# A change to a kernel

A Trainium2 kernel in Tile for eight cores. Each change is traced through the code before it is run; then its result is given, and at the end why.

## The inputs

From the reference program:

~~~python
D_MODEL = 1024
BATCH = 1
SEQ = 512
DEPTH = 1
HEAD_DIM = 64
N_HEADS_MOBA = 8
N_HEADS_SB = 8
WIDTH_MOBA = N_HEADS_MOBA * HEAD_DIM
WIDTH_SB = N_HEADS_SB * HEAD_DIM
MOBA_BLOCK = 256
MOBA_TOPK = 3
MOBA_Q_CHUNK = 16
SB_Q_BLOCK = 128
REL_BUCKETS = 32
REL_MAX_DIST = 128
NORM_EPS = 1e-6
NEG_INF = -1e30
PROJ_SPLITS = [WIDTH_MOBA] * 4 + [WIDTH_SB] * 4 + [D_MODEL] * 2
IN_WIDTH = sum(PROJ_SPLITS)
SPLIT_POINTS = [int(c) for c in np.cumsum(PROJ_SPLITS)[:-1]]
kernel_name = "hybrid_moba_stickbreaking_block"
_drawn_inputs = setup_float32
def setup_float32(seed: int = 0) -> dict:
    key = jax.random.key(0)
    ks = jax.random.split(key, 10)
    f32 = jnp.float32
    x = jax.random.normal(ks[0], (BATCH, SEQ, D_MODEL), f32)
    norm_w = 1.0 + 0.02 * jax.random.normal(ks[1], (DEPTH, D_MODEL), f32)
    w_in = jax.random.normal(ks[2], (DEPTH, D_MODEL, IN_WIDTH), f32) * D_MODEL ** -0.5
    merge_gate_b = 0.01 * jax.random.normal(ks[3], (DEPTH, 2 * D_MODEL), f32)
    q_norm_w = 1.0 + 0.02 * jax.random.normal(ks[4], (DEPTH, HEAD_DIM), f32)
    k_norm_w = 1.0 + 0.02 * jax.random.normal(ks[5], (DEPTH, HEAD_DIM), f32)
    rel_bias = 0.2 * jax.random.normal(ks[6], (N_HEADS_MOBA, REL_BUCKETS), f32)
    w_up_moba = jax.random.normal(ks[7], (DEPTH, WIDTH_MOBA, D_MODEL), f32) * WIDTH_MOBA ** -0.5
    w_up_sb = jax.random.normal(ks[8], (DEPTH, WIDTH_SB, D_MODEL), f32) * WIDTH_SB ** -0.5
    w_out = jax.random.normal(ks[9], (DEPTH, D_MODEL, D_MODEL), f32) * D_MODEL ** -0.5
    return {"x": x, "norm_w": norm_w, "w_in": w_in, "merge_gate_b": merge_gate_b,
            "q_norm_w": q_norm_w, "k_norm_w": k_norm_w, "rel_bias": rel_bias,
            "w_up_moba": w_up_moba, "w_up_sb": w_up_sb, "w_out": w_out}
def setup_float32(seed=0):
    import zlib
    import numpy as np
    out = dict(_drawn_inputs(seed))
    spreads = {}
    factors = {'norm_w': 7.659,
     'merge_gate_b': 42.633,
     'q_norm_w': 8.0,
     'k_norm_w': 8.0,
     'rel_bias': 6.823}
    for name, (base, spread) in spreads.items():
        noise = np.random.default_rng([zlib.crc32(name.encode()), seed]).standard_normal(out[name].shape)
        drawn = base * np.exp(spread * noise) if base else spread * noise
        out[name] = __import__('jax').numpy.asarray(drawn.astype(out[name].dtype))
    for name, factor in factors.items():
        out[name] = (out[name] * factor).astype(out[name].dtype)
    return out
def setup_inputs():
    return {k: jnp.asarray(v).astype(jnp.bfloat16) for k, v in setup_float32(0).items()}
~~~

## The kernel

This version passes the check below.

~~~python
import math
import ml_dtypes
import numpy as np
import concourse.bass as bass
from concourse import mybir
from concourse.libnrt import PhysicalAddress, get_dma_mask_from_physical, logical_to_physical_core_id
BF = mybir.dt.bfloat16
F32 = mybir.dt.float32
F32R = mybir.dt.float32r
A = mybir.AluOpType
AF = mybir.ActivationFunctionType
AX = mybir.AxisListType
NEG = -1e30
EPS = 1e-6
GROUPS = [list(range(8))]
NW = 384
def input_shard_spec():
    return {"rel_bias": (("core_a", "core_b", "hbm"), None)}
def _bucket(n):
    if n < 16:
        return max(n, 0)
    v = 16 + int(np.float32(np.log(np.float32(n) / np.float32(16.0))) / np.float32(math.log(8.0)) * np.float32(16))
    return min(v, 31)
def _onehot():
    oh = np.zeros((33, NW), np.float32)
    for m in range(NW):
        dist = 255 - m
        oh[32 if dist < 0 else _bucket(dist), m] = 1.0
    return oh.astype(ml_dtypes.bfloat16)
def kernel(tc, ins, outs):
    nc = tc.nc
    V, S, G, T = nc.vector, nc.scalar, nc.gpsimd, nc.tensor
    nc.scalar.preload_act_table_set("natural_log_exp_and_others")
    oh_dram = nc.inline_tensor(_onehot(), name="onehot_buckets")
    with (
        tc.sbuf_pool(name="sb", bufs=1) as sb,
        tc.psum_pool(name="ps", bufs=8) as pp,
        tc.tile_pool(name="dr", bufs=1, space=bass.MemoryType.DRAM) as dr,
    ):
        def ps(name, dt=F32, n=512):
            return pp.tile([128, n], dt, name=name, tag="b")
        def st(shape, dt, name):
            return sb.tile(shape, dt, name=name)
        x0 = ins["x"][0]
        nw8 = st([8, 128], BF, "nw8")
        rbc = st([128, 1], BF, "rbc")
        qkn = st([128, 1], BF, "qkn")
        c31 = st([128, 1], F32, "c31")
        rb = st([33, 1], BF, "rb")
        xT = st([128, 8, 512], BF, "xT")
        wqk, wv, wz = (st([128, 8, 2, 64], BF, n) for n in ("wqk", "wv", "wz"))
        wqkb = st([128, 8, 128], BF, "wqkb")
        wg = st([128, 8, 256], BF, "wg")
        oh = st([33, NW], BF, "oh")
        gsm = st([128, 2], BF, "gsm")
        row = st([1, NW], BF, "row")
        xmy = st([128, 4, 128], BF, "xmy")
        wup = st([128, 8, 1024], BF, "wup")
        wout = [st([128, 8, 256], BF, f"wout{c}") for c in range(4)]
        hT = st([128, 256], BF, "hT")
        win = ins["w_in"][0].rearrange("(t p) (s c) -> p t s c", p=128, c=512)
        wing = ins["w_in"][0].rearrange("(t p) (s c) -> p t s c", p=128, c=1024)
        ident = st([128, 128], BF, "ident")
        warm = st([128, 512], BF, "warm")
        ones = st([128, 128], BF, "ones")
        blkr = st([128, 128], F32R, "blkr")
        epsr = st([128, 128], F32R, "epsr")
        flip = st([128, 128], BF, "flip")
        smask = st([128, 256], BF, "smask")
        nincl = st([128, 128], F32R, "nincl")
        nones = st([128, 128], F32R, "nones")
        qm, km, qs, ks = (st([128, 512], F32R, n) for n in ("qm", "km", "qs", "ks"))
        vv = st([128, 4, 128], BF, "vv")
        xr = st([128, 8, 512], F32R, "xr")
        xsq = st([128, 8, 512], BF, "xsq")
        wqkr = st([128, 8, 128], F32R, "wqkr")
        xb = st([128, 8, 512], BF, "xb")
        xh = st([128, 8, 512], BF, "xh")
        nwf = st([128, 8], F32, "nwf")
        og = [st([128, 8, 256], BF, f"og{c}") for c in range(2)]
        qknf = st([128, 1], F32, "qknf")
        nwb = st([128, 8], BF, "nwb")
        R = st([128, 512], F32, "R")
        mcol = st([128, 4], F32R, "mcol")
        identr = st([128, 128], F32R, "identr")
        rcol = st([128, 4], F32, "rcol")
        sq = st([128, 512], F32R, "sq")
        rq = st([128, 512], F32, "rq")
        HS = [slice(0, 256), slice(256, 512)]
        QT = [slice(i * 128, (i + 1) * 128) for i in range(4)]
        def scale_w(eng, dst, src, k0, k1):
            n = dst.shape[2]
            eng.tensor_tensor(dst[:, k0:k1, :], src[:, k0:k1].rearrange("p t g c -> p t (g c)"),
                              nwb[:, k0:k1].unsqueeze(2).broadcast_to([128, k1 - k0, n]), op=A.mult)
        E = mybir.EngineType
        with tc.manual_schedule(engines={E.SP, E.PE, E.DVE, E.Activation, E.Pool}):
            nc.sync.dma_start_transpose(out=xT[:, 0:4, :], in_=x0[:, 0:512])
            pid = nc.sync.partition_id()
            nc.sync.dma_start_transpose(out=xT[:, 4:8, :], in_=x0[:, 512:1024])
            V.memset(rbc[:], 0.0)
            S.dma_start(out=nw8[:], in_=ins["norm_w"][0].rearrange("(t p) -> t p", p=128))
            def load_w(eng, p, w, s0, s1):
                for g, s in enumerate((s0, s1)):
                    eng.dma_start(out=w[:, :, g] if len(w.shape) == 4 else w[:, :, g * 64:(g + 1) * 64],
                                  in_=win[:, :, s, bass.ds(p * 64, 64)])
            rbd = ins["rel_bias"][:, :]
            S.dma_start(out=rbc[0:32, :], in_=rbd.rearrange("o r -> r o"))
            gpid = nc.gpsimd.partition_id()
            apid = nc.scalar.partition_id()
            def load_g(eng, p, w, g, s):
                eng.dma_start(out=w[:, :, g] if len(w.shape) == 4 else w[:, :, g * 64:(g + 1) * 64],
                              in_=win[:, :, s, bass.ds(p * 64, 64)])
            load_g(G, gpid, wqk, 0, 0)
            load_g(S, apid, wqk, 1, 1)
            V.memset(warm[:], 0.0)
            S.dma_start(out=oh[:], in_=oh_dram[:, :])
            load_w(nc.sync, pid, wv, 2, 6)
            load_w(nc.sync, pid, wz, 3, 7)
            G.memset(ident[:], 0.0)
            G.affine_select(out=ident[:], in_=ident[:], compare_op=A.not_equal, fill=1.0, base=0,
                            pattern=[[-1, 128]], channel_multiplier=1)
            load_w(G, gpid, wqkb, 4, 5)
            V.memset(rb[:], NEG)
            V.memset(ones[:], 1.0)
            V.memset(blkr[:].bitcast(F32), 0.0)
            V.memset(blkr[0:64, 0:64].bitcast(F32), 1.0 / 64)
            V.memset(blkr[64:128, 64:128].bitcast(F32), 1.0 / 64)
            V.memset(nones[:].bitcast(F32), -1.0)
            V.memset(smask[:], 0.0)
            for z in (qm, km, qs, ks):
                V.memset(z[64:128, :].bitcast(F32), 0.0)
            V.tensor_copy(identr[:], ident[:])
            V.tensor_scalar(epsr[:], ident[:], EPS, None, op0=A.mult)
            def mk_xb(k):
                V.tensor_scalar(xb[:, k, :], xT[:, k, :], nwf[:, k:k + 1], None, op0=A.mult)
            p_w = ps("p_w")
            def warmup(n, p_w=p_w):
                for _ in range(n):
                    T.matmul(p_w[:], lhsT=warm[:, 0:128], rhs=warm[:], start=True, stop=True)
            warmup(9)
            p_s = pp.tile([128, 8], BF, name="p_s", tag="b")
            T.transpose(p_s[:], nw8[:], ident[0:8, 0:8])
            V.tensor_copy(xr[:, 0, :], xT[:, 0, :])
            V.tensor_copy(nwb[:], p_s[:])
            V.tensor_copy(nwf[:], p_s[:])
            V.tensor_scalar(rb[0:32, :], rbc[0:32, :], 8.0, None, op0=A.mult)
            V.tensor_copy(xr[:, 1, :], xT[:, 1, :])
            G.tensor_copy(xr[:, 2, :], xT[:, 2, :])
            G.tensor_copy(xr[:, 3, :], xT[:, 3, :])
            warmup(2)
            p_r0 = ps("p_r0")
            T.matmul(p_r0[0:1, 0:NW], lhsT=rb[:], rhs=oh[:], start=True, stop=True)
            def bias_row2():
                rd = row[:]
                nc.sync.dma_start(out=rbc[64:65, :], in_=rbd[:, 31:32])
                nc.sync.dma_start(out=rbc[96:97, :], in_=rbd[:, 31:32])
                nc.sync.dma_start(out=qkn[0:64, :], in_=ins["q_norm_w"].rearrange("o r -> r o"))
                nc.sync.dma_start(out=qkn[64:128, :], in_=ins["k_norm_w"].rearrange("o r -> r o"))
                nc.sync.dma_start(out=hT[:], in_=bass.AP(rd.tensor, rd.offset, [list(rd.ap[0]), [1, 128], [1, 256]]))
            wov = ins["w_out"][0].rearrange("(t p) d -> p t d", p=128)
            def load_out(c, t0=0, t1=8):
                nc.sync.dma_start(out=wout[c][:, t0:t1, :], in_=wov[:, t0:t1, c * 256:(c + 1) * 256])
            def late_loads():
                bias_row2()
                for g in range(2):
                    nc.sync.dma_start(out=wg[:, :, g * 128:(g + 1) * 128],
                                      in_=wing[:, :, 4 + g, bass.ds(pid * 128, 128)])
                mgb = ins["merge_gate_b"].rearrange("o (g d) -> (o g) d", g=2)
                nc.sync.dma_start(out=gsm[:], in_=mgb[:, bass.ds(pid * 128, 128)].rearrange("g p -> p g"))
                for h in range(2):
                    nc.sync.dma_start(out=xmy[h * 64:(h + 1) * 64],
                                      in_=x0[bass.ds(pid * 64, 64), :].rearrange("p (c h f) -> p c h f", h=2, f=128)[:, :, h])
                nc.sync.dma_start(out=wup[0:64], in_=ins["w_up_moba"][0].rearrange("(h p) d -> p h d", p=64))
                nc.sync.dma_start(out=wup[64:128], in_=ins["w_up_sb"][0].rearrange("(h p) d -> p h d", p=64))
                load_out(0)
                load_out(1)
            p_qk, p_sc = ps("p_qk"), ps("p_sc")
            def mm(p, w, rhs, k, lo=0):
                T.matmul(p[:], lhsT=w[:, k, lo:lo + 128], rhs=rhs[:, k, :], start=(k == 0), stop=(k == 7))
            def mm_sc(k):
                if k == 0:
                    T.matmul(p_sc[:, 0:4], lhsT=warm[:, 0:128], rhs=warm[:, 0:4], start=True, stop=False)
                for t in range(4):
                    T.matmul(p_sc[:, t:t + 1], lhsT=xsq[:, k, QT[t]], rhs=ones[:, 0:1], start=False, stop=False)
                if k == 6:
                    T.matmul(p_sc[:, 0:4], lhsT=warm[:, 0:128], rhs=warm[:, 0:4], start=False, stop=True)
            for k in range(6):
                S.activation(xsq[:, k, :], xT[:, k, :], AF.Square)
                if k == 3:
                    S.copy(row[:], p_r0[0:1, 0:NW])
            mm_sc(0)
            mm_sc(1)
            for k in range(0, 8, 2):
                scale_w(V, wqkr, wqk, k, k + 2)
            G.memset(qm[64:65, 256:512].bitcast(F32), 1.0)
            G.memset(qm[96:97, 384:512].bitcast(F32), 1.0)
            for k in range(4, 6):
                V.tensor_copy(xr[:, k, :], xT[:, k, :])
            for k in range(6, 8):
                G.tensor_copy(xr[:, k, :], xT[:, k, :])
            G.memset(flip[:], 0.0)
            G.affine_select(out=flip[:], in_=flip[:], compare_op=A.not_equal, fill=1.0, base=-127,
                            pattern=[[1, 128]], channel_multiplier=1)
            for c in range(2):
                m = smask[:, c * 128:(c + 1) * 128]
                G.affine_select(out=m, in_=m, compare_op=A.is_gt, fill=NEG, base=0,
                                pattern=[[1, 128]], channel_multiplier=-1)
            G.memset(nincl[:].bitcast(F32), -1.0)
            G.affine_select(out=nincl[:].bitcast(F32), in_=nincl[:].bitcast(F32), compare_op=A.is_ge, fill=0.0,
                            base=0, pattern=[[-1, 128]], channel_multiplier=1)
            for k in (7, 6):
                V.tensor_tensor(xsq[:, k, :], xT[:, k, :], xT[:, k, :], op=A.mult)
            for k in range(8):
                mm_sc(k) if k not in (0,1,6) else None
            mm_sc(6)
            late_loads()
            for k in range(2):
                mk_xb(k)
            V.tensor_scalar(mcol[:], p_sc[:, 0:4], 1.0 / 1024, EPS, op0=A.mult, op1=A.add)
            for k in range(2, 8):
                mk_xb(k)
            V.tensor_copy(qknf[:], qkn[:])
            for k in range(8):
                T.matmul(p_qk[:], lhsT=wqk[:, k].rearrange("p g c -> p (g c)"), rhs=xb[:, k, :], start=(k == 0), stop=(k == 7))
            for h in range(2):
                S.activation(sq[:, HS[h]], p_qk[:, HS[h]], AF.Square)
            V.tensor_scalar(c31[64:128, :], rbc[64:128, :], 8.0, None, op0=A.mult)
            V.tensor_scalar(km[64:65, 0:128], ones[64:65, :], c31[64:65, :], None, op0=A.mult)
            V.tensor_scalar(km[96:97, 128:256], ones[96:97, :], c31[96:97, :], None, op0=A.mult)
            p_qkb = ps("p_qkb")
            mrow = [mcol[:, t:t + 1].broadcast_to([128, 128]) for t in range(4)]
            for k in range(2):
                mm(p_qkb, wqkb, xb, k)
            p_mse = ps("p_mse")
            p_ms = [ps("p_ms0"), ps("p_ms1")]
            for t in range(4):
                T.matmul(p_mse[:, QT[t]], lhsT=mrow[t], rhs=identr[:], start=True, stop=True)
            S.activation(R[:], p_mse[:], AF.Ln)
            S.activation(rcol[:], mcol[:].bitcast(F32), AF.Ln)
            S.activation(R[:], R[:], AF.Exp, scale=-0.5)
            mm(p_qkb, wqkb, xb, 2)
            mm(p_qkb, wqkb, xb, 3)
            for h in range(2):
                T.matmul(p_ms[h][:, 0:256], lhsT=blkr[:], rhs=sq[:, HS[h]], start=True, stop=False)
                for t in range(2):
                    T.matmul(p_ms[h][:, QT[t]], lhsT=mrow[2 * h + t], rhs=epsr[:], start=False, stop=(t == 1))
            for k in range(4, 8):
                mm(p_qkb, wqkb, xb, k)
            for h in range(2):
                S.activation(rq[:, HS[h]], p_ms[h][:, 0:256], AF.Ln)
            for h in range(2):
                S.activation(rq[:, HS[h]], rq[:, HS[h]], AF.Exp, scale=-0.5)
            S.activation(rcol[:], rcol[:], AF.Exp, scale=-0.5)
            S.preload_act_table_set("softplus")
            V.scalar_tensor_tensor(qs[0:64, :], in0=p_qkb[0:64, :], scalar=0.125, in1=R[0:64, :],
                                   op0=A.mult, op1=A.mult)
            V.tensor_tensor(ks[0:64, :], p_qkb[64:128, :], R[64:128, :], op=A.mult)
            for h in range(2):
                V.scalar_tensor_tensor(qm[0:64, HS[h]], in0=p_qk[0:64, HS[h]], scalar=qknf[0:64, :],
                                       in1=rq[0:64, HS[h]], op0=A.mult, op1=A.mult)
                V.scalar_tensor_tensor(km[0:64, HS[h]], in0=p_qk[64:128, HS[h]], scalar=qknf[64:128, :],
                                       in1=rq[64:128, HS[h]], op0=A.mult, op1=A.mult)
            for k in range(8):
                G.tensor_tensor(xh[:, k, :], xb[:, k, :], R[:], op=A.mult)
            for c in range(2):
                G.memset(og[c][:], 0.0)
            p_v = ps("p_v")
            def mm_v(t):
                for k in range(8):
                    T.matmul(p_v[:, QT[t]], lhsT=xb[:, k, QT[t]], rhs=wv[:, k].rearrange("p g c -> p (g c)"),
                             start=(k == 0), stop=(k == 7))
            p_z = ps("p_z")
            def mm_z(k0, k1):
                for k in range(k0, k1):
                    T.matmul(p_z[:], lhsT=wz[:, k].rearrange("p g c -> p (g c)"), rhs=xb[:, k, :],
                             start=(k == 0), stop=(k == 7))
            mm_z(0, 6)
            zB, sA, zC, zA, sB, sC = (ps(n) for n in ("zB", "sA", "zC", "zA", "sB", "sC"))
            sreg = [sA[:, 0:128], sA[:, 128:384], sB[:, 0:384], sC[:, 0:512]]
            T.matmul(zB[:, 128:512], lhsT=ks[:, QT[1]], rhs=qs[:, 128:512], start=True, stop=False)
            T.matmul(zB[:, 0:128], lhsT=ks[:, QT[3]], rhs=qs[:, 384:512], start=False, stop=False)
            T.matmul(zB[:, 0:256], lhsT=ident[:], rhs=smask[:, 0:256], start=False, stop=True)
            T.matmul(zC[:, 0:256], lhsT=ks[:, QT[2]], rhs=qs[:, 256:512], start=True, stop=False)
            T.matmul(zC[:, 0:128], lhsT=ident[:], rhs=smask[:, 0:128], start=False, stop=True)
            T.matmul(zA[:], lhsT=ks[:, QT[0]], rhs=qs[:], start=True, stop=False)
            T.matmul(zA[:, 0:128], lhsT=ident[:], rhs=smask[:, 0:128], start=False, stop=True)
            zreg = {"B": (zB[:, 0:512], slice(0, 512)), "C": (zC[:, 0:256], slice(512, 768)),
                    "A": (zA[:, 0:512], slice(768, 1280))}
            spos = {3: slice(0, 128), 1: slice(128, 512), 2: slice(512, 768), 0: slice(768, 1280)}
            sp = st([128, 1280], F32R, "sp")
            wT = st([128, 1280], BF, "wT")
            def suffix(b, later):
                for out, j in later:
                    T.matmul(out, lhsT=nones[:], rhs=sp[:, spos[j]], start=False, stop=False, skip_group_check=True)
                T.matmul(zreg[b][0], lhsT=nincl[:], rhs=sp[:, zreg[b][1]], start=False, stop=True,
                         skip_group_check=True)
            def weights(b):
                S.activation(wT[:, zreg[b][1]], zreg[b][0], AF.Exp)
            for b in "BCA":
                S.activation(sp[:, zreg[b][1]], zreg[b][0], AF.Softplus)
            S.preload_act_table_set("exp_and_others")
            zs = st([128, 512], F32, "zs")
            sg = st([128, 512], F32, "sg")
            sz = st([128, 512], F32, "sz")
            mx = st([128, 4], F32, "mx")
            den = st([128, 4], F32, "den")
            P = [st([128, 128 * (i + 1)], BF, f"P{i}") for i in range(4)]
            pT = st([128, 10, 128], BF, "pT")
            def mm_s(i):
                n = 128 * (i + 1)
                T.matmul(sreg[i], lhsT=qm[:, QT[i]], rhs=km[:, 0:n], start=True, stop=False)
                near = 128 * min(i + 1, 2)
                T.matmul(sreg[i][:, n - near:n], lhsT=flip[:], rhs=hT[:, 256 - near:256], start=False, stop=True)
            def rowmax(i):
                V.reduce_max(mx[:, i:i + 1], sreg[i], axis=AX.X)
                V.tensor_scalar(mx[:, i:i + 1], mx[:, i:i + 1], -0.125, None, op0=A.mult)
            mm_s(0)
            mm_s(1)
            rowmax(0)
            rowmax(1)
            mm_z(6, 8)
            for i in range(2, 4):
                mm_s(i)
                rowmax(i)
            V.tensor_tensor(zs[:], p_z[:], R[:], op=A.mult)
            suffix("C", [(zC[:, 128:256], 3)])
            suffix("B", [(zB[:, 384:512], 3), (zB[:, 256:512], 2)])
            suffix("A", [(zA[:, 384:512], 3), (zA[:, 256:512], 2), (zA[:, 128:512], 1)])
            for i in range(4):
                S.activation(P[i][:], sreg[i], AF.Exp, scale=0.125, bias=mx[:, i:i + 1], accum_out=den[:, i:i + 1])
            for b in "CBA":
                weights(b)
            for i in range(4):
                V.reciprocal(den[:, i:i + 1], den[:, i:i + 1])
                V.tensor_scalar(P[i][:], P[i][:], den[:, i:i + 1], None, op0=A.mult)
            off = (0, 1, 3, 6)
            PT = [pp.tile([128, 8, 128], BF, name=f"PT{c}", tag="b") for c in range(2)]
            def tr(i):
                for j in range(i + 1):
                    T.transpose(PT[i // 2][:, off[i] + j - (3 if i >= 2 else 0), :], P[i][:, QT[j]], ident[:])
            def evac(c):
                b0, n = ((0, 3), (3, 7))[c]
                V.tensor_copy(pT[:, b0:b0 + n, :], PT[c][:, 0:n, :])
            p_g = [ps("p_g0"), ps("p_g1")]
            gsrc = st([128, 2, 8, 64], BF, "gsrc")
            gbf = st([128, 2], F32, "gbf")
            def gate_logits(g, k0, k1):
                for k in range(k0, k1):
                    mm(p_g[g], wg, xh, k, g * 128)
            def gate_tanh(g):
                S.activation(gsrc[:, g].rearrange("p s f -> p (s f)"), p_g[g][:], AF.Tanh, scale=0.5,
                             bias=gbf[:, g:g + 1])
            V.tensor_scalar(gbf[:], gsm[:], 0.5, None, op0=A.mult)
            mm_v(0)
            mm_v(1)
            mm_v(2)
            tr(0)
            tr(1)
            evac(0)
            mm_v(3)
            tr(2)
            tr(3)
            V.tensor_tensor(vv[:], p_v[:].rearrange("p (t c) -> p t c", t=4),
                            rcol[:].unsqueeze(2).broadcast_to([128, 4, 128]), op=A.mult)
            evac(1)
            gate_logits(0, 0, 5)
            S.activation(sg[:], zs[:], AF.Tanh, scale=0.5)
            p_oab = ps("p_oab")
            ob = p_oab[64:128, :]
            T.matmul(ob[:, 128:512], lhsT=vv[:, 1, 64:128], rhs=wT[:, spos[1]], start=True, stop=False)
            T.matmul(ob[:, 256:512], lhsT=vv[:, 2, 64:128], rhs=wT[:, spos[2]], start=False, stop=False)
            T.matmul(ob[:, 384:512], lhsT=vv[:, 3, 64:128], rhs=wT[:, spos[3]], start=False, stop=False)
            T.matmul(ob[:, 128:512], lhsT=vv[:, 0, 64:128], rhs=wT[:, 896:1280], start=False, stop=True)
            T.matmul(ob[:, 0:128], lhsT=vv[:, 0, 64:128], rhs=wT[:, 768:896], start=True, stop=True)
            def pv(i):
                for j in range(i + 1):
                    T.matmul(p_oab[0:64, QT[i]], lhsT=vv[:, j, 0:64], rhs=pT[:, off[i] + j, :], start=(j == 0), stop=(j == i))
            for i in range(4):
                pv(i)
            V.scalar_tensor_tensor(sz[:], in0=sg[:], scalar=1.0, in1=zs[:], op0=A.add, op1=A.mult)
            osrc = st([128, 8, 64], BF, "osrc")
            V.scalar_tensor_tensor(osrc[:].rearrange("p s f -> p (s f)"), in0=p_oab[:], scalar=0.5, in1=sz[:],
                                   op0=A.mult, op1=A.mult)
            V.tensor_copy(wout[2][0:1, 0, 0:1], osrc[0:1, 0, 0:1])
            V.tensor_copy(wout[2][0:1, 4, 0:1], osrc[0:1, 0, 0:1])
            gate_logits(0, 5, 8)
            gate_tanh(0)
            gate_logits(1, 0, 8)
            gate_tanh(1)
            V.tensor_copy(wout[3][0:1, 0, 0:1], gsrc[0:1, 1, 0, 0:1])
            V.tensor_copy(wout[3][0:1, 4, 0:1], gsrc[0:1, 1, 0, 0:1])
            act = st([128, 8, 64], BF, "act")
            gate = st([128, 2, 8, 64], BF, "gate")
            with tc.collective(replica_groups=GROUPS, shared_outs=[act[:], gate[:]], sems=3) as cc:
                inc = cc.remote_dma_broadcast_einops(act[:], osrc[:], remote_sem=cc.sems[0],
                                                     rearrange="R p S f -> S p R f")
                ginc = [cc.remote_dma_broadcast_einops(gate[:, g], gsrc[:, g], remote_sem=cc.sems[1 + g],
                                                       rearrange="R p S f -> S p R f") for g in range(2)]
                cc.wait_inc(cc.sems[0], inc, acquire=[act[:]])
                for g in range(2):
                    cc.wait_inc(cc.sems[1 + g], ginc[g], acquire=[gate[:, g]])
            for c, t0 in ((2, 0), (2, 4), (3, 0), (3, 4)):
                load_out(c, t0, t0 + 4)
            gs = st([128, 512], BF, "gs")
            gp = st([128, 256], BF, "gp")
            y = st([128, 8, 64], BF, "y")
            gf = gate[:].rearrange("p g s f -> p g (s f)")
            yf = y[:].rearrange("p s f -> p (s f)")
            ysb = [st([128, 512], BF, f"ysb{g}") for g in range(2)]
            tg = [st([128, 512], BF, f"tg{g}") for g in range(2)]
            for q in range(4):
                pair = [ps(f"p_ya{q}"), ps(f"p_yb{q}")]
                for d2 in range(2):
                    d = 2 * q + d2
                    for h in range(8):
                        for rows, p in ((slice(0, 64), pair[0]), (slice(64, 128), pair[1])):
                            T.matmul(p[:, d2 * 64:(d2 + 1) * 64], lhsT=wup[rows, h, d * 128:(d + 1) * 128],
                                     rhs=act[rows, h, :], start=(h == 0), stop=(h == 7))
                cs = slice(q * 128, (q + 1) * 128)
                S.copy(ysb[0][:, cs], pair[0][:, 0:128])
                S.activation(ysb[1][:, cs], pair[1][:, 0:128], AF.Copy, scale=0.5)
                if q == 0:
                    V.tensor_scalar(gs[:], gf[:, 0], 0.5, 0.5, op0=A.mult, op1=A.add)
                if q == 1:
                    hs = HS[0]
                    V.tensor_tensor(tg[0][:, hs], ysb[0][:, hs], gs[:, hs], op=A.mult)
                    V.tensor_tensor(tg[0][:, hs], tg[0][:, hs], ysb[1][:, hs], op=A.add)
                    V.tensor_tensor(tg[1][:, hs], ysb[1][:, hs], gf[:, 1, hs], op=A.mult)
                    V.tensor_scalar(gp[:], gf[:, 1, HS[1]], 1.0, None, op0=A.add)
                    V.tensor_tensor(yf[:, hs], tg[0][:, hs], tg[1][:, hs], op=A.add)
                if q == 3:
                    hs = HS[1]
                    V.tensor_tensor(tg[0][:, hs], ysb[0][:, hs], gs[:, hs], op=A.mult)
                    V.tensor_tensor(tg[1][:, hs], ysb[1][:, hs], gp[:], op=A.mult)
                    V.tensor_tensor(yf[:, hs], tg[0][:, hs], tg[1][:, hs], op=A.add)
            p_o = [ps(f"p_o{c}") for c in range(4)]
            o = [st([128, 128], BF, f"o{c}") for c in range(4)]
            warmup(3, ps("p_w2"))
            for c in range(4):
                for d in range(8):
                    for h in range(2):
                        T.matmul(p_o[c][h * 64:(h + 1) * 64, 0:128], lhsT=y[:, d, :],
                                 rhs=wout[c][:, d, h * 128:(h + 1) * 128], start=(d == 0), stop=(d == 7))
                V.tensor_tensor(o[c][:], p_o[c][:, 0:128], xmy[:, c, :], op=A.add)
            ov = outs[0][0].rearrange("(r p) (c f) -> c p r f", p=64, c=4)
            ogs = [og[c // 2][(c % 2) * 64:(c % 2 + 1) * 64] for c in range(4)]
            with tc.collective(replica_groups=GROUPS, shared_outs=ogs, sems=4) as cc:
                for arm in tc.SwitchCoreId([E.Pool, E.SP]):
                    rank = arm.logical % 8
                    base = arm.logical - rank
                    phys = [logical_to_physical_core_id(base + r, arm.node_id_4, trn_type="TRN2") for r in range(8)]
                    dst = PhysicalAddress.from_phys(phys[0], node_id=arm.node_id_4)
                    masks = [get_dma_mask_from_physical(p, phys[0]) for p in phys]
                    for c in range(4):
                        for h in range(2):
                            cc.remote_dma(ogs[c][:, rank, h * 128:(h + 1) * 128], o[c][h * 64:(h + 1) * 64, :],
                                          remote_sem=cc.sems[c], pid=dst.pnc, routing_id=dst.rid,
                                          dma_engine_mask=masks[rank])
                    if rank == 0:
                        for c in range(4):
                            cc.wait_inc(cc.sems[c], 2 * sum(m.bit_count() for m in masks), acquire=[ogs[c]])
                        for c in range(4):
                            nc.sync.dma_start(out=ov[c], in_=ogs[c])
~~~

## The check

Each version is built for the chip and then run in the instruction-level simulator with its race detector on. The run must end, and the outputs must be finite and agree with the reference within bounds. A version can fail by a data race, a semaphore race, a deadlock, NaN or inf, wrong values, a read of memory that it has not written, or a refusal by the build. The simulator fills memory that was never written with NaN and refuses most reads of bytes that still belong to an earlier tile. Tile gives a tile its slot at its first write; tiles of one tag take their slots in the order in which the code first writes them, while other ready work may be reordered; a deadlock over slots is found when the kernel is built. The race detector takes semaphore waits and drains, with what follows from them, as order. Queue order serves between TensorE's matmuls and transposes, except in the row-tile case below; on another engine it does not order a compute instruction's write after an earlier compute instruction's read, whatever the distance. It also counts as data races, when nothing orders them, two engines on one PSUM bank and 32-partition quadrant, reads included; two matmuls from different row tiles of one tiling mode into one bank and quadrant; and two Pool instructions in which different Q7 cores both read or both write the same 16 partitions, the cores being counted from each operand's start partition. A wait on an engine's compute instruction covers its earlier compute instructions. Most reads of SBUF or PSUM bytes last written under another tensor's name are refused, padding included.

## Change 1, to the kernel above

~~~diff
--- before.py
+++ after.py
@@ -95,23 +95,24 @@
         E = mybir.EngineType
         with tc.manual_schedule(engines={E.SP, E.PE, E.DVE, E.Activation, E.Pool}):
             nc.sync.dma_start_transpose(out=xT[:, 0:4, :], in_=x0[:, 0:512])
+            nc.sync.dma_start_transpose(out=xT[:, 4:8, :], in_=x0[:, 512:1024])
             pid = nc.sync.partition_id()
-            nc.sync.dma_start_transpose(out=xT[:, 4:8, :], in_=x0[:, 512:1024])
             V.memset(rbc[:], 0.0)
-            S.dma_start(out=nw8[:], in_=ins["norm_w"][0].rearrange("(t p) -> t p", p=128))
+            rbd = ins["rel_bias"][:, :]
             def load_w(eng, p, w, s0, s1):
                 for g, s in enumerate((s0, s1)):
                     eng.dma_start(out=w[:, :, g] if len(w.shape) == 4 else w[:, :, g * 64:(g + 1) * 64],
                                   in_=win[:, :, s, bass.ds(p * 64, 64)])
-            rbd = ins["rel_bias"][:, :]
-            S.dma_start(out=rbc[0:32, :], in_=rbd.rearrange("o r -> r o"))
             gpid = nc.gpsimd.partition_id()
             apid = nc.scalar.partition_id()
-            def load_g(eng, p, w, g, s):
-                eng.dma_start(out=w[:, :, g] if len(w.shape) == 4 else w[:, :, g * 64:(g + 1) * 64],
-                              in_=win[:, :, s, bass.ds(p * 64, 64)])
-            load_g(G, gpid, wqk, 0, 0)
-            load_g(S, apid, wqk, 1, 1)
+            def load_g(eng, p, w, g, s, ks):
+                eng.dma_start(out=w[:, ks, g], in_=win[:, ks, s, bass.ds(p * 64, 64)])
+            load_g(G, gpid, wqk, 0, 0, slice(0, 4))
+            load_g(S, apid, wqk, 1, 1, slice(0, 4))
+            S.dma_start(out=nw8[:], in_=ins["norm_w"][0].rearrange("(t p) -> t p", p=128))
+            S.dma_start(out=rbc[0:32, :], in_=rbd.rearrange("o r -> r o"))
+            load_g(G, gpid, wqk, 0, 0, slice(4, 8))
+            load_g(S, apid, wqk, 1, 1, slice(4, 8))
             V.memset(warm[:], 0.0)
             S.dma_start(out=oh[:], in_=oh_dram[:, :])
             load_w(nc.sync, pid, wv, 2, 6)
@@ -146,10 +147,7 @@
             V.tensor_scalar(rb[0:32, :], rbc[0:32, :], 8.0, None, op0=A.mult)
             V.tensor_copy(xr[:, 1, :], xT[:, 1, :])
             G.tensor_copy(xr[:, 2, :], xT[:, 2, :])
-            G.tensor_copy(xr[:, 3, :], xT[:, 3, :])
             warmup(2)
-            p_r0 = ps("p_r0")
-            T.matmul(p_r0[0:1, 0:NW], lhsT=rb[:], rhs=oh[:], start=True, stop=True)
             def bias_row2():
                 rd = row[:]
                 nc.sync.dma_start(out=rbc[64:65, :], in_=rbd[:, 31:32])
@@ -184,20 +182,22 @@
                     T.matmul(p_sc[:, t:t + 1], lhsT=xsq[:, k, QT[t]], rhs=ones[:, 0:1], start=False, stop=False)
                 if k == 6:
                     T.matmul(p_sc[:, 0:4], lhsT=warm[:, 0:128], rhs=warm[:, 0:4], start=False, stop=True)
-            for k in range(6):
+            for k in range(7):
                 S.activation(xsq[:, k, :], xT[:, k, :], AF.Square)
-                if k == 3:
-                    S.copy(row[:], p_r0[0:1, 0:NW])
             mm_sc(0)
             mm_sc(1)
-            for k in range(0, 8, 2):
+            for k in range(0, 4, 2):
                 scale_w(V, wqkr, wqk, k, k + 2)
+            V.tensor_copy(xr[:, 3, :], xT[:, 3, :])
+            V.tensor_copy(xr[:, 4, :], xT[:, 4, :])
+            for g in range(2):
+                V.tensor_tensor(wqkr[:, 4:8, g * 64:(g + 1) * 64], wqk[:, 4:8, g],
+                                nwb[:, 4:8].unsqueeze(2).broadcast_to([128, 4, 64]), op=A.mult)
+            V.tensor_tensor(xsq[:, 7, :], xT[:, 7, :], xT[:, 7, :], op=A.mult)
+            for k in range(5, 8):
+                G.tensor_copy(xr[:, k, :], xT[:, k, :])
             G.memset(qm[64:65, 256:512].bitcast(F32), 1.0)
             G.memset(qm[96:97, 384:512].bitcast(F32), 1.0)
-            for k in range(4, 6):
-                V.tensor_copy(xr[:, k, :], xT[:, k, :])
-            for k in range(6, 8):
-                G.tensor_copy(xr[:, k, :], xT[:, k, :])
             G.memset(flip[:], 0.0)
             G.affine_select(out=flip[:], in_=flip[:], compare_op=A.not_equal, fill=1.0, base=-127,
                             pattern=[[1, 128]], channel_multiplier=1)
@@ -208,29 +208,37 @@
             G.memset(nincl[:].bitcast(F32), -1.0)
             G.affine_select(out=nincl[:].bitcast(F32), in_=nincl[:].bitcast(F32), compare_op=A.is_ge, fill=0.0,
                             base=0, pattern=[[-1, 128]], channel_multiplier=1)
-            for k in (7, 6):
-                V.tensor_tensor(xsq[:, k, :], xT[:, k, :], xT[:, k, :], op=A.mult)
-            for k in range(8):
-                mm_sc(k) if k not in (0,1,6) else None
+            mm(p_qk, wqkr, xr, 0)
+            mm(p_qk, wqkr, xr, 1)
+            mm_sc(2)
+            mm(p_qk, wqkr, xr, 2)
+            mm(p_qk, wqkr, xr, 3)
+            mm_sc(3)
+            mm(p_qk, wqkr, xr, 4)
+            mm(p_qk, wqkr, xr, 5)
+            p_r0 = ps("p_r0")
+            T.matmul(p_r0[0:1, 0:NW], lhsT=rb[:], rhs=oh[:], start=True, stop=True)
+            S.copy(row[:], p_r0[0:1, 0:NW])
+            mm_sc(4)
+            mm_sc(5)
+            mm_sc(7)
             mm_sc(6)
-            late_loads()
+            mm(p_qk, wqkr, xr, 6)
+            mm(p_qk, wqkr, xr, 7)
             for k in range(2):
                 mk_xb(k)
             V.tensor_scalar(mcol[:], p_sc[:, 0:4], 1.0 / 1024, EPS, op0=A.mult, op1=A.add)
+            for h in range(2):
+                S.activation(sq[:, HS[h]], p_qk[:, HS[h]], AF.Square)
+            late_loads()
             for k in range(2, 8):
                 mk_xb(k)
             V.tensor_copy(qknf[:], qkn[:])
-            for k in range(8):
-                T.matmul(p_qk[:], lhsT=wqk[:, k].rearrange("p g c -> p (g c)"), rhs=xb[:, k, :], start=(k == 0), stop=(k == 7))
-            for h in range(2):
-                S.activation(sq[:, HS[h]], p_qk[:, HS[h]], AF.Square)
             V.tensor_scalar(c31[64:128, :], rbc[64:128, :], 8.0, None, op0=A.mult)
             V.tensor_scalar(km[64:65, 0:128], ones[64:65, :], c31[64:65, :], None, op0=A.mult)
             V.tensor_scalar(km[96:97, 128:256], ones[96:97, :], c31[96:97, :], None, op0=A.mult)
             p_qkb = ps("p_qkb")
             mrow = [mcol[:, t:t + 1].broadcast_to([128, 128]) for t in range(4)]
-            for k in range(2):
-                mm(p_qkb, wqkb, xb, k)
             p_mse = ps("p_mse")
             p_ms = [ps("p_ms0"), ps("p_ms1")]
             for t in range(4):
@@ -238,6 +246,8 @@
             S.activation(R[:], p_mse[:], AF.Ln)
             S.activation(rcol[:], mcol[:].bitcast(F32), AF.Ln)
             S.activation(R[:], R[:], AF.Exp, scale=-0.5)
+            mm(p_qkb, wqkb, xb, 0)
+            mm(p_qkb, wqkb, xb, 1)
             mm(p_qkb, wqkb, xb, 2)
             mm(p_qkb, wqkb, xb, 3)
             for h in range(2):
~~~

### Trace

1. The diff, hunk by hunk.
 - Hunk 1: both transposing loads of `xT` go ahead of `partition_id` on sync. `nw8` and `rbc[0:32]` loads move behind a first half of `wqk`. `load_g` takes a slice `ks`, so `wqk` arrives as four DMAs (tiles 0:4 and 4:8, g = 0 on G, g = 1 on S).
 - Hunk 2: `G.tensor_copy(xr[:, 3, :]...)` is dropped there, and the early `p_r0` with its matmul goes.
 - Hunk 3: the Square loop runs to 7 without the `row` copy. `wqkr` is scaled by `scale_w` for 0:4 and by two `tensor_tensor` for 4:8. `xr` 3 and 4 go to V, 5 to 7 to G, `xsq[7]` to V earlier.
 - Hunk 4: `p_qk` is now built from `wqkr` and `xr`, interleaved with `mm_sc`. `p_r0` and the `row` copy follow `mm(..., 5)`; `late_loads` moves after the `sq` activations; the first two `p_qkb` matmuls leave.
 - Hunk 5: those two matmuls reappear after `p_mse`.

2. Does `load_g` still fit its tile? `w[:, ks, g]` on `wqk` [128, 8, 2, 64] gives [128, 4, 64]. `win[:, ks, s, bass.ds(p * 64, 64)]` gives [128, 4, 64]. The name `ks` hides the tile `ks` only inside the function. `wqkb` is three-dimensional, but it goes through `load_w`, which keeps its branch. The four calls cover g = 0 with 0:4 and 4:8, and g = 1 with 0:4 and 4:8, so all of `wqk` is written.

3. Are the moved DMAs safe against each other? The two transposes are both issued from SP, so they form one stream; of one transpose against another, the Trainium skill's DMA page warns only where they are in different streams, and no other transposing DMA is printed. `S.dma_start(out=rbc[0:32, :]...)` writes after `V.memset(rbc[:], 0.0)`, which is still earlier in the code, so Tile gives the DMA its wait. `gpid`, `apid` and `pid` are each taken on their engine before the first DMA that uses them.

4. Who writes each operand of the new matmuls? `mm(p_qk, wqkr, xr, k)` reads `wqkr[:, k, 0:128]` and `xr[:, k, :]`.
 - k = 0: `scale_w(V, wqkr, wqk, 0, 2)` and `V.tensor_copy(xr[:, 0, :]...)`.
 - k = 3: `scale_w(V, ..., 2, 4)` and the new V copy of `xr` 3.
 - k = 4: `wqkr[:, 4:8, 0:64]` and `[..., 64:128]` from the g loop; `xr` 4 on V.
 - k = 7: the same g loop; `xr` 7 from the G loop `range(5, 8)`.
 - k = 1, 2, 5, 6: `xr` 1 on V, 2 on G, 5 and 6 on G.
 Every index has one writer earlier in the code. The g-loop operands are all [128, 4, 64], with `nwb[:, 4:8]` broadcast to that shape, all in SBUF starting at partition 0. `nwb` is copied from `p_s` before.

5. Are the matmul operands legal? Both are F32R, the stationary one 128 columns and the moving one 512, output 512 fp32, one bank. They are written through F32R outputs by V and G, not by bitcast. The `ks`/`qs` matmul into `zA` uses the same widths and dtype; the 128×512 moving limit holds for all dtypes by the tensor engine page. `G.tensor_copy` has SBUF operands only.

6. Is the value of `p_qk` the same? It was sum over k of w · bf16(x · norm_w). It is now sum of (w · norm_w) · x with F32R operands: mathematically equal, and the bf16 rounding of `xb` is gone. `p_ms` normalises with `mcol` times EPS as before, on the same unscaled `p_qk`. Head order: columns 0:64 are g = 0 (query) and 64:128 are g = 1 (key), as in "p t g c -> p t (g c)". The later reads `p_qk[0:64]` and `p_qk[64:128]` match. The logits are large through the q/k factors of 8, so small rounding changes matter somewhat, but this one shrinks the error.

7. `p_sc` group: does the interleaving with `p_qk` clear bits? `mm_sc(0)` opens with `start=True` on `p_sc`; `mm(p_qk, ..., 0)` has its start in another tile of tag "b", so another bank. Order of `mm_sc` is 0, 1, 2, 3, 4, 5, 7, 6, which is the former order; 6 closes the group. Operands: `xsq` 0 to 6 from S, 7 from V, `ones` from V. Every tile index is summed once.

8. Could S race V over `xsq`? The old loop `for k in (7, 6)` is removed, V now writes only 7 and S writes 6. No double write.

9. PSUM slots, eight in tag "b". First writes before: p_w, p_s, p_r0, p_sc, p_qk, p_qkb, p_mse, p_ms0, p_ms1. Now: p_w, p_s, p_sc, p_qk, p_r0, p_mse, p_qkb, p_ms0, p_ms1. Eight fit; the ninth, `p_ms1`, needs a freed slot. `p_w` ends with `warmup(2)`, early on PE; `p_s` ends with the V copies into `nwb`, `nwf`. Neither release waits on something behind `p_ms1`. After that `p_z`, `zB` and the rest are unchanged in order, and `p_sc`, `p_r0`, `p_mse` are released by reads that precede them.

10. Can the engine queues deadlock? PE order: warmups, transpose, `mm_sc` 0 and 1, `p_qk` 0 and 1, and so on. Its needs: V queue up to `xsq[:, 7]`, which waits only on `wqk`, `xT`, `nwb`; G up to `xr` 7, which waits on `xT`; S Squares, which wait on `xT`. S then reaches `S.copy(row[:], p_r0[0:1, 0:NW])`, waiting on PE's `p_r0`, which needs `rb` (V, from `rbc`) and `oh`, both issued earlier. PE's remaining work before that needs nothing from S after Square 6. Then V's `mcol` waits for `mm_sc(6)`, and S's `sq` waits for `p_qk` 7; PE waits for neither until `p_mse` and `p_ms`. No cycle.

11. The sync queue: `late_loads` issues the `hT` load, which reads `row`. `S.copy(row...)` stands earlier in the code, so the dependency is a read after that write, and it is met without any sync DMA behind it. `qknf` on V waits for `qkn`, issued before `hT`; `c31` waits for `rbc` rows 64 and 96, also issued there. All V readers stand after `late_loads`.

12. Moved `p_qkb` matmuls: k runs 0, 1, 2, 3, then 4 to 7, start on 0, stop on 7. `xb` 0 to 7 is written on V before `qknf`. `p_mse` needs only `mcol` and `identr`. `p_qkb` and `p_mse` lie in different banks, so S reading `p_mse` beside PE writing `p_qkb` does not collide.

13. Bank conflicts elsewhere: S reads `p_r0` while PE writes `p_sc` and `p_qk`; V reads `p_sc` after its last matmul while S reads `p_qk`. These are separate live tiles, each padded to a bank.

14. Pool neighbours: the G copies of `xr` 5 to 7 now precede `G.memset(qm[64:65, ...])` and `G.memset(qm[96:97, ...])`. The two memsets hit different partitions. `qm[64:128]` was zeroed by V earlier, so that order is a cross-engine wait. `flip`, `smask` and `nincl` chains keep their own order, starting at partition 0 each.

15. Weighing: the riskiest new access is PE's read of `wqkr` and `xr`, split over V and G; step 4 closes it with a writer for each index, and the g loop fills 4:8. Slot pressure closes with `p_w` and `p_s` released early. No fault was found; a small remaining risk is an unseen builder rule or a numeric bound. The forecast is a pass.

Verdict before the run: it passes the check (chance of passing: 92 in 100).

### Result

The version passed the check.

## Why change 1 passed

A near version read memory that it had not written, or went out of bounds:

~~~text
concourse.bass_interp.WorkerFailure: Worker process crashed during simulation: 1 (exit code 1), 2 (exit code 1), 3 (exit code 1), 4 (exit code 1), 5 (exit code 1), 6 (exit code 1), 7 (exit code 1), 8 (exit code 1)
Worker 1 raised RuntimeError: Attempt to read data for sbuf tensor row_116 (id: 19) accessed memory that's uninitialized
(The other workers' errors are in this exception's `raised`, and on stderr.)
~~~

From that version to this one (the hunks that bear on the fault; 3 others are left out):

~~~diff
--- before.py
+++ after.py
@@ -216,4 +217,7 @@
             mm(p_qk, wqkr, xr, 4)
             mm(p_qk, wqkr, xr, 5)
+            p_r0 = ps("p_r0")
+            T.matmul(p_r0[0:1, 0:NW], lhsT=rb[:], rhs=oh[:], start=True, stop=True)
+            S.copy(row[:], p_r0[0:1, 0:NW])
             mm_sc(4)
             mm_sc(5)
@@ -222,7 +226,4 @@
             mm(p_qk, wqkr, xr, 6)
             mm(p_qk, wqkr, xr, 7)
-            p_r0 = ps("p_r0")
-            T.matmul(p_r0[0:1, 0:NW], lhsT=rb[:], rhs=oh[:], start=True, stop=True)
-            late_loads()
             for k in range(2):
                 mk_xb(k)
@@ -230,5 +231,5 @@
             for h in range(2):
                 S.activation(sq[:, HS[h]], p_qk[:, HS[h]], AF.Square)
-            S.copy(row[:], p_r0[0:1, 0:NW])
+            late_loads()
             for k in range(2, 8):
                 mk_xb(k)
~~~

The place where the change could most easily have broken is the `row` chain: `p_r0` matmul, then `S.copy(row[:], p_r0[0:1, 0:NW])`, then the load of `hT` inside `late_loads()`, through `bias_row2()` and its `rd = row[:]`. Tile orders a read after a write only if the write is traced first, so the code order of these lines decides what the DMA waits for. In this version the copy follows `mm(p_qk, wqkr, xr, 5)`, and `late_loads()` stands later, after the two `sq` activations, so the `hT` load waits for the copy.

The near version had `late_loads()` directly after the `p_r0` matmul and `S.copy(row[:], ...)` after the `sq` activations. Its `hT` load was therefore traced before anything had written `row`, and had no write to wait for. The message names exactly that tensor: `row_116`, "accessed memory that's uninitialized". Three more hunks between the two versions are not printed; in the printed ones only the `p_r0` lines, the copy and `late_loads()` move, and the order of the copy and `late_loads()` decides whether `row` is written before it is read. The rule comes from the code order and from Tile's tracking of dependencies by access history; the message confirms the tensor.

On a chip. No chip run of this version is shown, and a pass in the simulator leaves that open.

The trace in hindsight. Step 11 decided it: "`S.copy(row...)` stands earlier in the code, so the dependency is a read after that write". That is the line whose order the near version broke. Step 9 holds: after `p_ms1` the next first write is indeed `p_z`, and `p_v` is first written only after the `p_z` and z-region matmuls. Step 10's "waits only on `wqk`, `xT`, `nwb`" is too narrow, since the V queue up to `xsq[:, 7]` also waits on `ident` from Pool, on `p_s` from PE and on the `rbc` load; all of these are issued earlier and close no cycle, so its conclusion stands. The pass settles step 9's slot doubt, step 10's queue doubt and step 6's numeric doubt for the simulator. Step 15 ranked the `wqkr` and `xr` reads as riskiest, though `row` was where a near version failed.

To carry over. When a change moves a producer and a helper whose body issues the reading DMA, expand the helper at its new call and check that the write is traced before it, as with `row` and `late_loads()`.
